# Transformer block: adaptive norm, top-256 sparse attention, gated feed-forward

A Trainium2 kernel in Tile, and a series of changes to it. Each change is traced through the code, then its result is given.

The kernel takes 1024 tokens as eight tiles of 128 rows and forms most large products as three float32r matmuls of high and low parts. Index scores and a threshold search select 256 keys per row; `small_d` handles attention for tiles 0 and 1, and `stages_d` handles tiles 2 to 7 as a software pipeline whose stage offsets are in `LAGS`. TensorE writes PSUM tiles of tag "ps", four of two banks each, and VectorE and ScalarE read them out, mostly into 35 SBUF slots, while GpSimd does side work such as weight splits. `tc.manual_schedule()` keeps the code's order, and waits derived from tile accesses order the engines. A tile's slot returns when its last reader is done, so the order in which stages are emitted decides how many slots are held at once.

## The inputs

The reference program's inputs, by name, type and shape:

~~~text
x: float32 [1, 1024, 1024]
c: float32 [1, 1024]
rel_bias: float32 [32, 8]
a_w_in: float32 [1, 1024, 584]
a_g_cq: float32 [1, 256]
a_g_ckv: float32 [1, 256]
a_w_uq: float32 [1, 256, 1024]
a_w_uk: float32 [1, 8, 128, 256]
a_w_uv: float32 [1, 8, 256, 128]
a_w_qi: float32 [1, 256, 512]
a_w_o: float32 [1, 1024, 1024]
b_w_in: float32 [0, 1024, 3088]
b_w_g2: float32 [0, 16, 512]
b_b_g: float32 [0, 512]
b_g_norm: float32 [0, 1024]
b_w_o: float32 [0, 1024, 1024]
ada_w: float32 [1, 1024, 6144]
ada_b: float32 [1, 6144]
g_mix: float32 [1, 1024]
g_ffn: float32 [1, 1024]
f_w_in: float32 [1, 1024, 5632]
f_conv_w: float32 [1, 3, 2816]
f_conv_b: float32 [1, 2816]
f_w_out: float32 [1, 2816, 1024]
g_final: float32 [1024]
~~~

## The kernel

This version passes the check below. Parts that the changes do not touch are left out, as marked.

~~~python
import heapq
import math
from contextlib import ExitStack
import numpy as np
import concourse.bass as bass
import concourse.tile as tile
from concourse import mybir
F = mybir.dt.float32
R = mybir.dt.float32r
U = mybir.dt.uint32
BF = mybir.dt.bfloat16
AF = mybir.ActivationFunctionType
OP = mybir.AluOpType
T, D, P = 1024, 1024, 128
NT, KD = T // P, D // P
H, HD, RANK = 8, 128, 256
IH, ID = 8, 64
A_IN = 584
NSEL = 256
DFF = 2816
NF = DFF // P
EPS = 1e-6
MASKED = -1.0e30
NEAR = 2 * P
NSLOT = 35
PASSES = 5
FILL_A = 4
FILL_1 = (3, 8, 13, 18, 23, 28)
FILL_2 = (0, 2, 4, 6, 8, 10)
SPLIT = 6
LAGS = ((0, 0), (1, 2), (2, 3), (3, 4))
STEPS_D = (0, 2, 4, 6, 8, 10, 12, 14, 16, 18)
STEEP = 2.0 ** 26
TOPK_STEPS = 26
ADA_AT, ADA_STEP = 10, 0.9
ON_ACT = (5, 7)
WO_AT = (24, 32, 38, 41, 44, 46, 48, 49)
I32 = mybir.dt.int32
LATER = (1.5, 3.0, 1.5)
LEAD = 2
D_LAG = 3
APART = 5
END_DVE = {(1, 0), (1, 1), (3, 0), (3, 1), (5, 0), (5, 1), (7, 1)}
END_LATER = (0.6, 1.9, 0.9, 1.4)
LOAD_AT = (3, 3)
FO_AT = (2, 4, 7)
def body(ctx, tc, a):
    nc = tc.nc
    pe, act, dve, pool = nc.tensor, nc.scalar, nc.vector, nc.gpsimd
    const = ctx.enter_context(tc.tile_pool(name="const", bufs=1))
    big_pool = ctx.enter_context(tc.tile_pool(name="big", bufs=2))
    slots = ctx.enter_context(tc.tile_pool(name="slots", bufs=NSLOT))
    dram = ctx.enter_context(tc.tile_pool(name="dram", bufs=1, space=bass.MemoryType.DRAM))
    ctx.enter_context(tc.manual_schedule())
    psum_ctx = ctx.enter_context(ExitStack())
    psum = psum_ctx.enter_context(tc.tile_pool(name="psum", bufs=4, space=bass.MemoryType.PSUM))
    def big(shape, dt, name):
        return big_pool.tile(shape, dt, name=name, tag="big")
    def slot(shape, dt, name):
        return slots.tile(shape, dt, name=name, tag="slot")
    def bank2(name):
        return psum.tile([P, 1024], F, name=name, tag="ps")
    def col(n, name, dt=F):
        return const.tile([P, n], dt, name=name)
    def cyc(n, name, bufs, dt=F):
        return const.tile([P, n], dt, name=name, tag=name, bufs=bufs)
    def split(dst_h, dst_l, src, low):
        act.copy(dst_h, src)
        low.tensor_tensor(dst_l, src, dst_h.bitcast(F), op=OP.subtract)
    def three(out, lh, ll, rh, rl, first, last):
        pe.matmul(out, lh, rh, start=first, stop=False)
        pe.matmul(out, lh, rl, start=False, stop=False)
        pe.matmul(out, ll, rh, start=False, stop=last)
    def pipelined(units, order):
        depth = max(lag for _, lag in order)
        for r in range(len(units) + depth):
            for s, lag in order:
                if 0 <= r - lag < len(units):
                    units[r - lag][s]()
    small = const.tile([P, 8 + 48 + 16 + 4 + 22 * 4 + 6 + 8], F, name="small")
    nc.sync.dma_start(small, a["small"])
# ... lines 82 to 91 left out
    ident = const.tile([P, P], F, name="ident")
    nc.sync.dma_start(ident, a["ident"])
    misc, misc_end = slot([P, 1024], F, "misc"), [0]
    def mis(n, dt=F):
        o = misc_end[0]
        misc_end[0] = o + n
        v = misc[:, o:o + n]
        return v if dt == F else v.bitcast(dt)
    tri = mis(P)
    ones = const.tile([P, P], F, name="ones")
# ... lines 102 to 106 left out
    def ada_load(m, k):
        w = slot([P, 1024], F, f"ada{m}_{k}")
        nc.sync.dma_start(w, a["ada_w"][k * P:(k + 1) * P, m * D:(m + 1) * D])
        return w
    def ada_step(acc, w, k):
        if k == 0:
            dve.tensor_scalar(acc, w, cond[:, 0:1], None, op0=OP.mult)
        else:
            dve.scalar_tensor_tensor(acc, w, cond[:, k:k + 1], acc, op0=OP.mult, op1=OP.add)
    def ada_cols(acc, m, name):
        ps = bank2("adac")
        for k in range(KD):
            pe.matmul(ps[:, k:k + 1], acc[:, k * P:(k + 1) * P], ones[:, 0:1], start=True, stop=True)
        out = col(8, name)
        dve.tensor_tensor(out, ps[:, 0:8], adab[:, m * 8:(m + 1) * 8], op=OP.add)
        return out
    def ada_row(acc, m, name):
        row = slot([P, 1024], F, name)
        nc.sync.dma_start(row, bass.AP(tensor=a["ada_b"].tensor, offset=a["ada_b"].offset + m * D,
                                       ap=[[0, P], [1, D]]))
        ps = bank2("adar")
        for j in range(2):
            pe.matmul(ps[:, j * 512:(j + 1) * 512], ones, acc[:, j * 512:(j + 1) * 512], start=True, stop=True)
        dve.tensor_tensor(row, ps, row, op=OP.add)
        return row
    def ada_all(m):
        acc = slot([P, 1024], F, f"acc{m}")
        for k in range(KD):
            ada_step(acc, ada_load(m, k), k)
        return acc
    ada = {}
    def ada_piece(m, k):
        if k == 0:
            ada[m] = slot([P, 1024], F, f"acc{m}")
        ada_step(ada[m], ada_load(m, k), k)
    def rstd(ss, n, width, name):
        t = cyc(width, name, 4)
        dve.tensor_scalar(t, ss, 1.0 / n, EPS, op0=OP.mult, op1=OP.add)
        r = cyc(width, name + "r", 4)
        pool.tensor_tensor(r, t, mhalf.to_broadcast([P, width]), op=OP.pow)
        return r
    def bc(cols):
        return cols[:, :, None].to_broadcast([P, cols.shape[-1], P])
    def norm(src):
        ss = cyc(1, "ss", 4)
        xn = slot([P, 1024], F, "xn")
        act.activation(xn, src, AF.Square, accum_out=ss)
        rs = rstd(ss, D, 1, "rx")
        dve.tensor_scalar(xn, src, rs, None, op0=OP.mult)
        return xn
    def modulate_t(xn, amul, shift, out_h, out_l, low):
        ps = bank2("xt")
        for k in range(KD):
            pe.transpose(ps[:, k * P:(k + 1) * P], xn[:, k * P:(k + 1) * P], ident)
        t = slot([P, KD, P], F, "ht")
        dve.tensor_tensor(t, ps.rearrange("p (k t) -> p k t", k=KD), bc(amul), op=OP.mult)
        dve.tensor_tensor(t, t, bc(shift), op=OP.add)
        split(out_h, out_l, t, low)
    x_in, xns, hts = {}, {}, {}
    def load_x(t):
        x_in[t] = slot([P, 1024], F, f"x{t}")
        nc.sync.dma_start(x_in[t], a["x"][t * P:(t + 1) * P, :])
    def to_ht(t):
        ps = bank2("xt")
        for k in range(KD):
            pe.transpose(ps[:, k * P:(k + 1) * P], xns[t][:, k * P:(k + 1) * P], ident)
        hts[t] = slot([P, KD, P], R, "h_h"), slot([P, KD, P], R, "h_l")
        split(*hts[t], ps.rearrange("p (k t) -> p k t", k=KD), dve)
    load_x(0)
    load_x(1)
# ... lines 177 to 195 left out
    for k in range(KD):
        act.activation(win_h[:, k], win[k], AF.Copy, scale=a_m[:, k:k + 1])
        dve.scalar_tensor_tensor(win_l[:, k], win[k], a_m[:, k:k + 1], win_h[:, k].bitcast(F),
                                 op0=OP.mult, op1=OP.subtract)
    acc_sh = slot([P, 1024], F, "acc0")
    sh_row = slot([P, A_IN], F, "shrow")
    def shift_row():
        sh_m = ada_cols(acc_sh, 0, "sh_m")
        part = slot([P, A_IN], F, "part")
        for k in range(KD):
            if k == 0:
                dve.tensor_scalar(part, win[k], sh_m[:, 0:1], None, op0=OP.mult)
            else:
                dve.scalar_tensor_tensor(part, win[k], sh_m[:, k:k + 1], part, op0=OP.mult, op1=OP.add)
        return part
    def shift_row2(part):
        ps = bank2("shr")
        pe.matmul(ps[:, 0:256], ones, part[:, 0:256], start=True, stop=True)
        pe.matmul(ps[:, 512:840], ones, part[:, 256:584], start=True, stop=True)
        act.copy(sh_row[:, 0:256], ps[:, 0:256])
        act.copy(sh_row[:, 256:584], ps[:, 512:840])
    cq_h, cq_l, ck_h, ck_l = {}, {}, {}, {}
    ki_h = slot([P, 1024], R, "kih")
    ki_l = slot([P, 1024], R, "kil")
# ... lines 220 to 223 left out
    def a_mm(t):
        h_h, h_l = hts[t]
        ps_a[t] = ps = bank2("win")
        for o0, c0, n in ((0, 0, 256), (512, 256, 328)):
            for k in range(KD):
                three(ps[:, o0:o0 + n], h_h[:, k], h_l[:, k], win_h[:, k, c0:c0 + n], win_l[:, k, c0:c0 + n],
                      k == 0, k == KD - 1)
    raws = {}
    def a_raw(t):
        ps = ps_a[t]
        raws[t] = raw = slot([P, A_IN], F, "raw")
        if t < 4:
            act.copy(raw[:, 0:256], ps[:, 0:256])
            act.copy(raw[:, 256:584], ps[:, 512:840])
        else:
            dve.tensor_tensor(raw[:, 0:256], ps[:, 0:256], sh_row[:, 0:256], op=OP.add)
            dve.tensor_tensor(raw[:, 256:584], ps[:, 512:840], sh_row[:, 256:584], op=OP.add)
# ... lines 241 to 258 left out
    def a_ct(t):
# ... lines 260 to 276 left out
        dve.tensor_tensor(ki_l[:, ts], pt[:, 512:640], ki_h[:, ts].bitcast(F), op=OP.subtract)
    def load_w2(src, c0, name):
        w = slot([P, 2, 512], F, name)
        nc.sync.dma_start(w, src.rearrange("(k p) n -> p k n", p=P)[:, :, c0:c0 + 512])
        wh = slot([P, 2, 512], R, name + "h")
        wl = slot([P, 2, 512], R, name + "l")
        split(wh, wl, w, pool)
        return wh, wl
    w_now = {}
    def prep(key):
        name, g = key
        w_now[key] = load_w2(a[name], g * 512, f"{name}{g}")
    wq = []
    def early():
        wq.extend(load_w2(a["a_w_qi"], 0, "wqi"))
        prep(("w_uv", 0))
        prep(("w_uv", 1))
# ... lines 294 to 296 left out
    def a_in(t):
        if t < NT:
            xns[t] = norm(x_in[t])
# ... lines 300 to 339 left out
    a_mm(7)
    a_ct(3)
    a_norm(5)
    a_raw(6)
    kt = big([P, H, T], F, "kt")
    vv = big([P, NT, H * HD], F, "vv")
    wq_h, wq_l = wq
    def unit_kq(name, g, h, dst, ch, cl, scale):
        wh, wl = w_now[name, g]
        ps = bank2("kp")
        for hf in range(2):
            for k in range(2):
                three(ps[:, hf * 512:(hf + 1) * 512], wh[:, k, h * P:(h + 1) * P], wl[:, k, h * P:(h + 1) * P],
                      ch[hf][:, k], cl[hf][:, k], k == 0, k == 1)
        if scale:
            act.activation(dst, ps, AF.Copy, scale=scale)
        else:
            act.copy(dst, ps)
    def unit_v(g, t):
        wh, wl = w_now["w_uv", g]
        ps = bank2("vp")
        for j in range(2):
            hf, o = divmod(t + j, 4)
            for k in range(2):
                sl = slice(o * P, (o + 1) * P)
                three(ps[:, j * 512:(j + 1) * 512], ck_h[hf][:, k, sl], ck_l[hf][:, k, sl],
                      wh[:, k], wl[:, k], k == 0, k == 1)
        act.copy(vv[:, t:t + 2, g * 512:(g + 1) * 512], ps.rearrange("p (j n) -> p j n", j=2))
    qt = {}
    fill = []
    for t0 in (0, 4):
        for g in range(2):
            for t in (t0, t0 + 2):
                fill.append((("w_uv", g), lambda g=g, t=t: unit_v(g, t)))
    for g in range(2):
        for h in range(4):
            fill.append((("w_ukt", g), lambda g=g, h=h: unit_kq("w_ukt", g, h, kt[:, 4 * g + h], ck_h, ck_l, None)))
    for g in range(2):
        for h in range(4):
            fill.append((("w_uq", g), lambda g=g, h=h: unit_kq("w_uq", g, h, qt[4 * g + h], cq_h, cq_l, HD ** -0.5)))
    keys = [("w_uv", 0), ("w_uv", 1), ("w_ukt", 0), ("w_ukt", 1), ("w_uq", 0), ("w_uq", 1)]
    def run_fill():
        key, f = fill.pop(0)
        f()
        i = keys.index(key)
        if all(k != key for k, _ in fill) and i + 3 < len(keys):
            prep(keys[i + 3])
    qi = [slot([P, 1024], R, f"qi{h}") for h in range(IH)]
    def q_idx(hf):
        t0 = 256 if hf == 0 else 0
        for j in range(4):
            ps = bank2("qi")
            ta, tb = qi[2 * j], qi[2 * j + 1]
            o = ps[:, t0:512]
            for k in range(2):
                three(o, wq_h[:, k, j * P:(j + 1) * P], wq_l[:, k, j * P:(j + 1) * P],
                      cq_h[hf][:, k, t0:], cq_l[hf][:, k, t0:], k == 0, k == 1)
            v = slice(hf * 512 + t0, hf * 512 + 512)
            act.copy(ta[0:64, v], o[0:64])
            act.copy(tb[64:128, v], o[64:128])
            dve.tensor_tensor(ta[64:128, v], o[0:64], ta[0:64, v].bitcast(F), op=OP.subtract)
            dve.tensor_tensor(tb[0:64, v], o[64:128], tb[64:128, v].bitcast(F), op=OP.subtract)
    relb = slot([32, H], F, "relb")
    nc.sync.dma_start(relb, a["rel_bias"])
    oneh = slot([32, 384], F, "oneh")
    nc.sync.dma_start(oneh, a["onehot"])
    ps = bank2("rb")
    pe.matmul(ps[0:H, 0:384], relb, oneh, start=True, stop=True)
    line = slot([H, 384], F, "line")
    act.copy(line, ps[0:H, 0:384])
    skew = dram.tile([H, P, 384], F, name="skew")
    nc.sync.dma_start(skew, line[:, None, :].to_broadcast([H, P, 384]))
    a_ct(4)
    q_idx(0)
    a_norm(6)
    a_raw(7)
# ... lines 416 to 425 left out
    order = slot([P, 1024], F, "order")
    nc.sync.dma_start(order, bass.AP(tensor=a["order"].tensor, offset=a["order"].offset, ap=[[0, P], [1, T]]))
    score = {}
    def b_unit(t, h):
        n = (t + 1) * P
        n2 = max(n - 512, 256) if n > 512 else 0
        sc = score[t]
        ps = bank2("ix")
        q = qi[h][:, t * P:(t + 1) * P]
        for c0, w in ((0, min(n, 512)), (512, n2)):
            if w:
                pe.matmul(ps[:, c0:c0 + w], q, ki_h[:, c0:c0 + w], start=True, stop=False)
                pe.matmul(ps[:, c0:c0 + w], q, ki_l[:, c0:c0 + w], start=False, stop=True)
        rl = slot([P, 1024], F, "rl")
        act.activation(rl[:, :n], ps[:, :n], AF.Relu, scale=w_abs[:, t, h:h + 1])
        dve.scalar_tensor_tensor(sc[:, :n], rl[:, :n], w_sgn[:, t, h:h + 1], (sc if h else order)[:, :n],
                                 op0=OP.mult, op1=OP.add)
        if h == IH - 1:
            dve.tensor_tensor(sc[:, t * P:n], sc[:, t * P:n], tri, op=OP.add)
    def b_pair(t):
        score[t] = slot([P, 1024], F, f"score{t}")
        score[t + 1] = slot([P, 1024], F, f"score{t + 1}")
        return [lambda h=h, u=u: b_unit(u, h) for h in range(IH) for u in (t, t + 1)]
    def exact(tiles, thr):
        m = len(tiles)
        b = mis(m, U)
        cand = mis(m, U)
# ... lines 453 to 457 left out
        def count(op, lim):
            for i, t in enumerate(tiles):
                n = (t + 1) * P
                s = lim if isinstance(lim, float) else lim[:, i:i + 1]
                dve.tensor_scalar(eq[:, :n], score[t][:, :n], s, 0.0, op0=op, op1=OP.add,
                                  accum_out=cnt[:, i:i + 1])
        count(OP.is_ge, 0.0)
        dve.tensor_scalar(b.bitcast(I32), cnt, float(NSEL), -1.0, op0=OP.is_ge, op1=OP.add)
# ... lines 466 to 483 left out
    def topk(tiles, passes):
# ... lines 485 to 514 left out
        def count(out, share=False):
            if share:
                dve.tensor_scalar(nthr, thr, -1.0, None, op0=OP.mult)
                for i, t in enumerate(tiles):
                    if t in ON_ACT:
                        n = (t + 1) * P
                        jk = slot([P, 1024], F, "jk")
                        act.activation(jk[:, :n], score[t][:, :n], AF.Sign, bias=nthr[:, i:i + 1],
                                       accum_out=out[:, i:i + 1])
            for i, t in enumerate(tiles):
                n = (t + 1) * P
                if not (share and t in ON_ACT):
                    dve.tensor_scalar(junks[i % 2][:, :n], score[t][:, :n], thr[:, i:i + 1], 0.0, op0=OP.is_ge, op1=OP.add,
                                      accum_out=out[:, i:i + 1])
                    yield
            if share:
                for i, t in enumerate(tiles):
                    if t in ON_ACT:
                        n = (t + 1) * P
                        dve.tensor_scalar(out[:, i:i + 1], out[:, i:i + 1], 0.5, n / 2.0, op0=OP.mult, op1=OP.add)
        def wide(mask):
            return mask[:, None, :].to_broadcast([P, 2, m])
# ... lines 537 to 565 left out
        for i, t in enumerate(tiles):
            n = (t + 1) * P
            pen = slot([P, 1024], F, "pen")
            act.activation(pen[:, :n], score[t][:, :n], AF.Relu, scale=steep[:, i:i + 1], bias=t2[:, i:i + 1])
            dve.scalar_tensor_tensor(pen[:, :n], score[t][:, :n], sg[:, i:i + 1], pen[:, :n],
                                     op0=OP.mult, op1=OP.subtract)
# ... lines 572 to 574 left out
        for i in range(m):
            j8 = j8s[i % 2]
            dve.scalar_tensor_tensor(j8, iota8, rank[:, i:i + 1], best[:, i], op0=OP.is_equal, op1=OP.mult,
                                     accum_out=thr[:, i:i + 1])
        dve.tensor_tensor(thr, thr, sg, op=OP.mult)
        yield from count(cnt)
# ... lines 581 to 584 left out
        tot = const.tile([1, 1], F, name="tk_tot", tag="tk_tot")
        pool.tensor_reduce(out=tot, in_=bads, axis=mybir.AxisListType.C, op=OP.add)
        toti = const.tile([1, 1], I32, name="tk_toti", tag="tk_toti")
# ... lines 588 to 597 left out
    nc.sync.dma_start(dens, a["dens"])
    o_sb = {}
    po_t = {}
    rsum_t = {}
    mns, near = {}, []
    def load_near():
        for i in range(2):
            near.append(slot([P, 4, NEAR], F, f"near{i}"))
            nc.sync.dma_start(near[i], bass.AP(tensor=skew.tensor, offset=skew.offset + 4 * i * P * 384 + 127,
                                               ap=[[383, P], [P * 384, 4], [1, NEAR]]))
    def make_mn(t, i):
        mns[t, i] = mn = slot([P, 4, NEAR], F, "mn")
        nb = near[i]
        if t < 2:
            if t == 1:
                pool.tensor_copy(mn[:, :, :P], nb[:, :, :P])
            j0 = 0 if t == 0 else P
            pool.tensor_tensor(mn[:, :, j0:j0 + P], nb[:, :, P:], tri[:, None, :].to_broadcast([P, 4, P]), op=OP.add)
        else:
            n = (t + 1) * P
            pool.tensor_tensor(mn, nb, score[t][:, None, n - NEAR:n].to_broadcast([P, 4, NEAR]), op=OP.add)
    def small_d(h):
        st = {}
        at = ((0, 0, P), (1, P, 2 * P))
        def qk():
            st["ps"] = ps = bank2("sm")
            for t, c0, n in at:
                pe.matmul(ps[:, c0:c0 + n], qt[h][:, t * P:t * P + P], kt[:, h, 0:n], start=True, stop=True)
            st["lg"] = lg = slot([P, 1024], F, "lg")
            mx = cyc(2, "mx", 4)
            st["rs"] = rs = cyc(4, "rsm", 4)
            for t, c0, n in at:
                dve.tensor_tensor_reduce(out=lg[:, c0:c0 + n], in0=ps[:, c0:c0 + n],
                                         in1=mns[t, h // 4][:, h % 4, :n], scale=-1.0,
                                         scalar=3.0e38, op0=OP.add, op1=OP.min, accum_out=mx[:, t:t + 1])
            for t, c0, n in at:
                act.activation(lg[:, c0:c0 + n], lg[:, c0:c0 + n], AF.Exp, bias=mx[:, t:t + 1], scale=-1.0,
                               accum_out=rs[:, t:t + 1])
            if h == 0:
                for t in range(2):
                    o_sb[t] = slot([P, H, HD], F, f"o{t}")
        def tr():
            for k in range(3):
                pe.transpose(st["ps"][:, 512 + k * P:512 + (k + 1) * P], st["lg"][:, k * P:(k + 1) * P], ident)
            act.copy(st["lg"][:, 512:896], st["ps"][:, 512:896])
            dve.reciprocal(st["rs"][:, 2:4], st["rs"][:, 0:2])
        def pv():
            for t, c0, n in at:
                po = st["ps"][:, t * P:t * P + HD]
                for k in range(t + 1):
                    pe.matmul(po, st["lg"][:, 512 + c0 + k * P:512 + c0 + (k + 1) * P],
                              vv[:, k, h * HD:(h + 1) * HD], start=k == 0, stop=k == t)
                act.activation(o_sb[t][:, h], po, AF.Copy, scale=st["rs"][:, 2 + t:3 + t])
        return qk, tr, pv
    def interleave(work, gen, steps, first=0):
        done = 0
        for i, f in enumerate(work):
            f()
            while gen is not None and done < (i + 1 - first) * steps / (len(work) - first):
                done += 1
                if next(gen, 0) == 0:
                    gen = None
        return gen
    def drain(gen):
        if gen is not None:
            for _ in gen:
                pass
    smalls = [small_d(h) for h in range(H)]
    def emit(h, stage):
        return [smalls[h][stage]] if 0 <= h < H else []
    def with_fills(work, at):
        out = []
        for i, f in enumerate(work):
            out += [f] + [run_fill] * at.count(i)
        return out
    for f in with_fills(b_pair(2) + b_pair(4), FILL_1):
        f()
    search = topk(tuple(range(2, SPLIT)), PASSES)
    work = with_fills(b_pair(6), FILL_2)
    nfill = 16 - FILL_A - len(FILL_1) - len(FILL_2)
    def make_small():
        for h in range(H):
            qt[h] = slot([P, T], F, f"q{h}")
        load_near()
        for t in range(2):
            for i in range(2):
                make_mn(t, i)
    work += [run_fill] * nfill + [make_small]
    for h in range(H + 3):
        work += [run_fill] * (h < H)
        work += emit(h - 1, 0)
        work += emit(h - 2, 1)
        work += emit(h - 3, 2)
    drain(interleave(work, search, TOPK_STEPS))
    def stages_d(t, h):
        n = (t + 1) * P
        nn = min(n, NEAR)
        far = n - nn
        st = {}
        def qk():
            pl = bank2("l")
            for c0 in range(0, n, 512):
                w = min(512, n - c0)
                pe.matmul(pl[:, c0:c0 + w], qt[h][:, t * P:(t + 1) * P], kt[:, h, c0:c0 + w], start=True, stop=True)
            mn = mns[t, h // 4][:, h % 4]
            lg = slot([P, 1024], F, "lg")
            st["lg"] = lg
            mx = cyc(2, "mx", 4)
            dve.tensor_tensor_reduce(out=lg[:, far:n], in0=pl[:, far:n], in1=mn[:, :nn], scale=-1.0, scalar=3.0e38,
                                     op0=OP.add, op1=OP.min, accum_out=mx[:, 0:1])
            m = mx[:, 0:1]
            if far:
                dve.tensor_tensor_reduce(out=lg[:, :far], in0=pl[:, :far], in1=score[t][:, :far], scale=-1.0,
                                         scalar=mx[:, 0:1], op0=OP.add, op1=OP.min, accum_out=mx[:, 1:2])
                m = mx[:, 1:2]
            if h == 0:
                rsum_t[t] = cyc(H, "rsum", 4)
            act.activation(lg[:, :n], lg[:, :n], AF.Exp, bias=m, scale=-1.0, accum_out=rsum_t[t][:, h:h + 1])
        def tr():
            lg = st["lg"]
            pt = bank2("pt")
            for k in range(t + 1):
                pe.transpose(pt[:, k * P:(k + 1) * P], lg[:, k * P:(k + 1) * P], ident)
            st["p"] = slot([P, 1024], F, "ptb")
            act.copy(st["p"][:, :n], pt[:, :n])
        def pv():
            if h == 0:
                po_t[t] = bank2("o")
            po = po_t[t]
            for k in range(t + 1):
                pe.matmul(po[:, h * HD:(h + 1) * HD], st["p"][:, k * P:(k + 1) * P], vv[:, k, h * HD:(h + 1) * HD],
                          start=k == 0, stop=k == t)
        def fin():
            if h == H - 1:
                po = po_t[t]
                rinv = cyc(H, "rinv", 2)
                dve.reciprocal(rinv, rsum_t[t])
                o_sb[t] = slot([P, H, HD], F, f"o{t}")
                dve.tensor_tensor(o_sb[t], po.rearrange("p (h v) -> p h v", h=H),
                                  rinv[:, :, None].to_broadcast([P, H, HD]), op=OP.mult)
        return [qk, tr, pv, fin]
    units = [stages_d(t, h) for t in range(2, NT) for h in range(H)]
    wo = []
    def prep_wo(gt_m):
        k = len(wo)
        w = slot([P, 1024], F, f"wo{k}")
        nc.sync.dma_start(w, a["w_o"][k * P:(k + 1) * P, :])
        pool.tensor_tensor(w, w, gt_m, op=OP.mult)
        wh = slot([P, 1024], R, f"woh{k}")
        wl = slot([P, 1024], R, f"wol{k}")
        split(wh, wl, w, pool)
        wo.append((wh, wl))
    side = {}
    def at(r, f):
        side.setdefault(r, []).append(f)
    r = ADA_AT
    for m, nm in ((2, "gt_m"), (3, "sh_f"), (4, "sc_f"), (5, "gt_f")):
        for k in range(KD):
            at(int(r), lambda m=m, k=k: ada_piece(m, k))
            r += ADA_STEP
        done = ada_row if m in (2, 5) else ada_cols
        at(int(r) + 3, lambda m=m, nm=nm, done=done: ada.__setitem__(nm, done(ada[m], m, nm)))
    for r in WO_AT:
        at(r, lambda: prep_wo(ada["gt_m"]))
    for t in range(NT):
        for i in range(2):
            if t >= 2:
                at(max(0, 8 * (t - 2) + 4 * i - 6), lambda t=t, i=i: make_mn(t, i))
    search = topk(tuple(range(SPLIT, NT)), PASSES)
    for r in range(len(units) + LAGS[-1][1]):
        if search is not None and r in STEPS_D:
            for _ in range(STEPS_D.count(r)):
                next(search, 0)
        if r == max(STEPS_D) + 1:
            drain(search)
            search = None
        for f in side.get(r, []):
            f()
        for s, lag in LAGS:
            if 0 <= r - lag < len(units):
                units[r - lag][s]()
    a_f = col(8, "a_f")
    dve.scalar_tensor_tensor(a_f, ada["sc_f"], 1.0, gffn, op0=OP.add, op1=OP.mult)
    ada["a_f"] = a_f
    sh_f = ada["sh_f"]
    x1 = {}
    x_r = {}
    hm = {}
    ost, xn1 = {}, {}
    def load_xr(t):
        x_r[t] = slot([P, 1024], F, f"xr{t}")
        nc.sync.dma_start(x_r[t], a["x"][t * P:(t + 1) * P, :])
    def w0(t):
        if t == 0:
            load_xr(0)
        if t + 1 < NT:
            load_xr(t + 1)
        pt = bank2("ot")
        for k in range(KD):
            pe.transpose(pt[:, k * P:(k + 1) * P], o_sb[t][:, k], ident)
        o_h = slot([P, KD, P], R, "o_h")
        o_l = slot([P, KD, P], R, "o_l")
        ost[t] = o_h, o_l
        split(o_h, o_l, pt.rearrange("p (k t) -> p k t", k=KD), dve)
    def w1(t):
        o_h, o_l = ost[t]
        ps = bank2("wo")
        for j in range(2):
            js = slice(j * 512, (j + 1) * 512)
            for k in range(KD):
                three(ps[:, js], o_h[:, k], o_l[:, k], wo[k][0][:, js], wo[k][1][:, js], k == 0, k == KD - 1)
        x1[t] = x_r[t]
        dve.tensor_tensor(x1[t], ps, x_r[t], op=OP.add)
        xn1[t] = norm(x1[t])
    comb = {}
    def comb_big(names):
        t = big([P, 4, 4, 512], R, "comb")
        for i, nm in enumerate(names):
            h, l = t[:, 2 * i], t[:, 2 * i + 1]
            comb[nm] = (lambda k, h=h: h[:, k]), (lambda k, l=l: l[:, k]), h, l
    def w2a(t, halves):
        hf, o = divmod(t, 4)
        hm[t] = g = slot([P, KD, P], F, f"hm{t}")
        for k in range(KD):
            pe.transpose(halves[k // 4][:, k % 4], xn1[t][:, k * P:(k + 1) * P], ident)
        for i in range(2):
            ks = slice(4 * i, 4 * i + 4)
            dve.tensor_tensor(g[:, ks], halves[i], bc(ada["a_f"][:, ks]), op=OP.mult)
        dve.tensor_tensor(g, g, bc(sh_f), op=OP.add)
    def w2b(t):
        hf, o = divmod(t, 4)
        g = hm[t]
        plain, other = ("b11", "s4") if hf == 0 else ("b22", "s3")
        sl = slice(o * P, (o + 1) * P)
        base = g[:, 4 * hf:4 * hf + 4]
        ph, plo = comb[plain][2][:, :, sl], comb[plain][3][:, :, sl]
        act.copy(ph, base)
        oh, olo = comb[other][2][:, :, sl], comb[other][3][:, :, sl]
        diff = slot([P, 4, P], F, "diff")
        dve.tensor_tensor(diff, g[:, 4 - 4 * hf:8 - 4 * hf], base, op=OP.subtract)
        act.copy(oh, diff)
        pool.tensor_tensor(plo, base, ph.bitcast(F), op=OP.subtract)
        pool.tensor_tensor(olo, diff, oh.bitcast(F), op=OP.subtract)
    raw, pair, fo = {}, {}, {}
    def load_up(c, j):
        raw[c, j] = w = slot([P, 2, 4, P], F, f"fw{c}_{j}")
        nc.sync.dma_start(w, a["f_w_in"][c, :, j].rearrange("p (h k m) -> p h k m", h=2, k=4))
    def blk(n, k):
        return n, k
# ... lines 847 to 856 left out
    def prep_sum(c, i):
        b0, b1, op, _ = prods[i]
        pair[c, i] = None
        if b1 is None:
            wsum[c, i] = raw[c, b0[0]][:, b0[1]]
        else:
            wsum[c, i] = ring[:, nsum[0] % 2]
            nsum[0] += 1
            pool.tensor_tensor(wsum[c, i], raw[c, b0[0]][:, b0[1]], raw[c, b1[0]][:, b1[1]], op=op)
    def prep_split(c, i):
        if (c, i) not in pair:
            prep_sum(c, i)
        pair[c, i] = w = slot([P, 2, 4, P], R, f"pr{c}_{i}")
        split(w[:, 0], w[:, 1], wsum[c, i], pool)
    def load_down(c):
        fo[c] = [slot([P, 1024], F, f"fo{c}")]
        nc.sync.dma_start(fo[c][0], a["f_w_out"][c * P:(c + 1) * P, :])
    def scale_down(c):
        pool.tensor_tensor(fo[c][0], fo[c][0], ada["gt_f"], op=OP.mult)
    def prep_down(c):
        w = fo[c][0]
        wh = slot([P, 1024], R, f"foh{c}")
        wl = slot([P, 1024], R, f"fol{c}")
        split(wh, wl, w, pool)
        fo[c] = wh, wl
    ut, vt, st, gs, bank_of = {}, {}, {}, {}, {}
    def bank(name):
        return banks.tile([P, 512], F, name=name, tag="bk")
    def product(c, i):
        bank_of[c, i] = ps = bank(f"m{i}")
        w = pair[c, i]
        rh, rl = comb[prods[i][3]][:2]
        for k in range(4):
            three(ps, w[:, 0, k], w[:, 1, k], rh(k), rl(k), k == 0, k == 3)
    lo_t, hi_t = slice(0, 512), slice(512, 1024)
    def after(c, i):
# ... lines 893 to 914 left out
            def taps():
                dve.scalar_tensor_tensor(s[:, 1:], u[:, :T - 1], cw[1], s[:, 1:], op0=OP.mult, op1=OP.add)
                dve.scalar_tensor_tensor(s[:, 2:], u[:, :T - 2], cw[0], s[:, 2:], op0=OP.mult, op1=OP.add)
                act.activation(s, s, AF.Gelu)
            later(LATER[0], taps)
        elif i == 6:
            v = vt[c]
            dve.tensor_tensor(v[:, hi_t], m, v[:, hi_t], op=OP.add)
            def gate():
                s = st[c]
                dve.tensor_tensor(s, s, v, op=OP.mult)
                g_h = slot([P, T], R, "g_h")
                act.copy(g_h, s)
                def low():
                    g_l = slot([P, T], R, "g_l")
                    dve.tensor_tensor(g_l, s, g_h.bitcast(F), op=OP.subtract)
                    gs[c] = g_h, g_l
                later(LATER[2], low)
            later(LATER[1], gate)
    def down_unit(cs, t, j):
        ps = bank("dn")
        js = slice(j * 512, (j + 1) * 512)
        tt = slice(t * P, (t + 1) * P)
        for c in cs:
            three(ps, gs[c][0][:, tt], gs[c][1][:, tt], fo[c][0][:, js], fo[c][1][:, js], c == cs[0], c == cs[-1])
        dve.tensor_tensor(x1[t][:, js], ps, x1[t][:, js], op=OP.add)
    clock, events, serial = [0.0], [], [0]
    def later(dt, f):
        serial[0] += 1
        heapq.heappush(events, (clock[0] + dt, serial[0], f))
    def on_pe(dur, f):
        while events and events[0][0] <= clock[0]:
            heapq.heappop(events)[2]()
        f()
        clock[0] += dur
    fin = {}
    def square(t, j):
        if j == 0:
            fin[t] = slot([P, 1024], F, "y"), slot([P, 1024], F, "sq"), cyc(2, "ss2", 4), cyc(2, "rc", 4), cyc(2, "rcr", 4)
        y, sq, ss, m, _ = fin[t]
        js = slice(j * 512, (j + 1) * 512)
        act.activation(sq[:, js], x1[t][:, js], AF.Square, scale=D ** -0.5, accum_out=ss[:, j:j + 1])
        if (t, j) not in END_DVE:
            pool.tensor_tensor(y[:, js], x1[t][:, js], gfin[:, js], op=OP.mult)
    def finish(t):
        y, _, ss, m, rs = fin[t]
        pool.tensor_scalar(m[:, 0:1], ss[:, 0:1], ss[:, 1:2], EPS, op0=OP.add, op1=OP.add)
        pool.tensor_tensor(rs[:, 0:1], m[:, 0:1], mhalf, op=OP.pow)
        def scale():
            whole = t < NT - 1
            for js in [slice(0, D)] if whole else [slice(0, 512), slice(512, D)]:
                if (t, js.stop // 512 - 1) in END_DVE:
                    dve.scalar_tensor_tensor(y[:, js], x1[t][:, js], rs[:, 0:1], gfin[:, js], op0=OP.mult, op1=OP.mult)
                else:
                    act.activation(y[:, js], y[:, js], AF.Copy, scale=rs[:, 0:1])
                (nc.sync if whole or js.start else nc.scalar).dma_start(a["out"][t * P:(t + 1) * P, js], y[:, js])
        later(END_LATER[2 + t % 2], scale)
    comb_big(("b11", "s4"))
    comb_big(("b22", "s3"))
    for r in range(NT):
        w0(r)
        if r == NT - 2:
            load_up(0, 1)
        if r == NT - 1:
            ring = slot([P, 2, 4, P], F, "ring")
            prep_split(0, 0)
            prep_sum(0, 1)
            prep_split(0, 1)
        if r >= 1:
            w1(r - 1)
        if r >= 2:
            pt = bank2("xt").rearrange("p (i k t) -> p i k t", i=2, k=4)
            w2a(r - 2, [pt[:, 0], pt[:, 1]])
            w2b(r - 2)
    w1(NT - 1)
    psum_ctx.close()
    banks = ctx.enter_context(tc.tile_pool(name="banks", bufs=8, space=bass.MemoryType.PSUM))
    def two_banks():
        return [bank("xt").rearrange("p (k t) -> p k t", k=4) for _ in range(2)]
    sums = {}
    terms = {"s1": (0, 4), "s7": (4, 4), "s6": (0, 0)}
    def sum_tile(nm, o):
        if o == 0:
            sums[nm] = [slot([P, 2, 512], F, f"{nm}s{i}") for i in range(2)]
        sl = slice(o * P, (o + 1) * P)
        x, y = terms[nm]
        for i in range(2):
            dve.tensor_tensor(sums[nm][i][:, :, sl], hm[o][:, x + 2 * i:x + 2 * i + 2],
                              hm[4 + o][:, y + 2 * i:y + 2 * i + 2], op=OP.add)
    def sum_split(nm):
        h, lo = [], []
        for i in range(2):
            h.append(slot([P, 2, 512], R, f"{nm}h{i}"))
            lo.append(slot([P, 2, 512], R, f"{nm}l{i}"))
            act.copy(h[i], sums[nm][i])
            dve.tensor_tensor(lo[i], sums[nm][i], h[i].bitcast(F), op=OP.subtract)
        comb[nm] = (lambda k: h[k // 2][:, k % 2]), (lambda k: lo[k // 2][:, k % 2])
    load_up(1, 1)
    w2a(NT - 2, two_banks())
    product(0, 0)
    load_up(0, 0)
# ... lines 1016 to 1023 left out
    product(0, 1)
    w2a(NT - 1, two_banks())
    product(1, 0)
    after(0, 1)
# ... lines 1028 to 1060 left out
    def run_plan(now):
        while plan and plan[0][0] <= now:
            _, _, f, arg = plan.pop(0)
            f(*arg)
    def steps(p):
        c, i = seq[p]
        q = p + LEAD
        for n in range(p, min(q + 2, len(seq))):
            if seq[n] not in summed:
                summed.add(seq[n])
                prep_sum(*seq[n])
        for n in range(p, min(q + 1, len(seq))):
            if seq[n] not in prepared:
                prepared.add(seq[n])
                prep_split(*seq[n])
        run_plan(7 * c + i)
# ... lines 1077 to 1106 left out
def _constants():
    dist = 255 - np.arange(384)
    n = np.maximum(dist, 0)
    ratio = np.log(np.maximum(n, 1).astype(np.float32) / np.float32(16)) / np.float32(math.log(8.0))
    large = np.minimum(16 + (ratio * 16).astype(np.int32), 31)
    bucket = np.where(n < 16, n, large)
    hot = (np.arange(32)[:, None] == bucket[None, :]).astype(np.float32)
    hot[31] -= 1.0
    tri = np.where(np.arange(P)[None, :] > np.arange(P)[:, None], MASKED, 0.0).astype(np.float32)
    return {"ident": np.eye(P, dtype=np.float32), "tri": tri, "onehot": hot, "dens": _quantiles()[1],
            "order": (-1.2e-38 * (1 + np.arange(T))).astype(np.float32)}
def _quantiles():
    n = (np.arange(2, NT)[None, :] * P + np.arange(P)[:, None] + 1).astype(np.float64)
    lo, hi = np.full(n.shape, -6.0), np.full(n.shape, 6.0)
    erf = np.vectorize(math.erf)
    for _ in range(50):
        mid = (lo + hi) / 2
        above = 0.5 * (1 - erf(mid / math.sqrt(2.0))) * n > NSEL
        lo, hi = np.where(above, mid, lo), np.where(above, hi, mid)
    d = n * np.exp(-lo * lo / 2) / math.sqrt(2 * math.pi)
    return lo.astype(np.float32), d.astype(np.float32)
def _arrays(i):
    c = np.ascontiguousarray
    def cols(v, n):
        return v.reshape(n, P).T
    small = np.concatenate([
# ... lines 1133 to 1135 left out
        np.tile(np.arange(8, dtype=np.float32), (P, 1))], axis=1)
# ... lines 1137 to 1148 left out
def kernel(**inputs):
    import concourse.bacc as bacc
    from concourse.bass_utils import run_bass_kernel_spmd
    arrays = _arrays({k: np.asarray(v) for k, v in inputs.items()})
    nc = bacc.Bacc("TRN2", target_bir_lowering=False, num_devices=1)
    aps = {k: nc.dram_tensor(f"in_{k}", v.shape, mybir.dt.from_np(v.dtype), kind="ExternalInput").ap()
           for k, v in arrays.items()}
    aps["out"] = nc.dram_tensor("out_0", (T, D), F, kind="ExternalOutput").ap()
    with tile.TileContext(nc) as tc, ExitStack() as ctx:
        body(ctx, tc, aps)
    r = run_bass_kernel_spmd(nc, [{f"in_{k}": v for k, v in arrays.items()}], core_ids=[0])
    return r.results[0]["out_0"].reshape(1, T, D)
~~~

## The check

Each version is built for the chip and then run in the instruction-level simulator with its race detector on. The run must end, and the outputs must be finite and agree with the reference within bounds. A version can fail by a data race (a PSUM bank conflict among them), a semaphore race, a deadlock, NaN or inf, wrong values, a read of memory that it has not written, or a refusal by the build. The simulator fills memory that was never written with NaN and refuses most reads of bytes that still belong to an earlier tile. Tile gives a tile its slot at its first write; tiles of one tag take their slots in the order in which the code first writes them, while other ready work may be reordered; a deadlock over slots is found when the kernel is built.

## Change 1, to the kernel above

~~~diff
--- before.py
+++ after.py
@@ -53,13 +53,15 @@
     dram = ctx.enter_context(tc.tile_pool(name="dram", bufs=1, space=bass.MemoryType.DRAM))
     ctx.enter_context(tc.manual_schedule())
     psum_ctx = ctx.enter_context(ExitStack())
-    psum = psum_ctx.enter_context(tc.tile_pool(name="psum", bufs=4, space=bass.MemoryType.PSUM))
+    psum = psum_ctx.enter_context(tc.tile_pool(name="psum", bufs=3, space=bass.MemoryType.PSUM))
     def big(shape, dt, name):
         return big_pool.tile(shape, dt, name=name, tag="big")
     def slot(shape, dt, name):
         return slots.tile(shape, dt, name=name, tag="slot")
     def bank2(name):
         return psum.tile([P, 1024], F, name=name, tag="ps")
+    def bank1(name):
+        return psum.tile([P, 512], F, name=name, tag="one", bufs=2)
     def col(n, name, dt=F):
         return const.tile([P, n], dt, name=name)
     def cyc(n, name, bufs, dt=F):
@@ -114,7 +116,7 @@
         else:
             dve.scalar_tensor_tensor(acc, w, cond[:, k:k + 1], acc, op0=OP.mult, op1=OP.add)
     def ada_cols(acc, m, name):
-        ps = bank2("adac")
+        ps = bank1("adac")
         for k in range(KD):
             pe.matmul(ps[:, k:k + 1], acc[:, k * P:(k + 1) * P], ones[:, 0:1], start=True, stop=True)
         out = col(8, name)
@@ -154,14 +156,6 @@
         rs = rstd(ss, D, 1, "rx")
         dve.tensor_scalar(xn, src, rs, None, op0=OP.mult)
         return xn
-    def modulate_t(xn, amul, shift, out_h, out_l, low):
-        ps = bank2("xt")
-        for k in range(KD):
-            pe.transpose(ps[:, k * P:(k + 1) * P], xn[:, k * P:(k + 1) * P], ident)
-        t = slot([P, KD, P], F, "ht")
-        dve.tensor_tensor(t, ps.rearrange("p (k t) -> p k t", k=KD), bc(amul), op=OP.mult)
-        dve.tensor_tensor(t, t, bc(shift), op=OP.add)
-        split(out_h, out_l, t, low)
     x_in, xns, hts = {}, {}, {}
     def load_x(t):
         x_in[t] = slot([P, 1024], F, f"x{t}")
@@ -388,7 +382,7 @@
     def q_idx(hf):
         t0 = 256 if hf == 0 else 0
         for j in range(4):
-            ps = bank2("qi")
+            ps = bank1("qi")
             ta, tb = qi[2 * j], qi[2 * j + 1]
             o = ps[:, t0:512]
             for k in range(2):
@@ -403,7 +397,7 @@
     nc.sync.dma_start(relb, a["rel_bias"])
     oneh = slot([32, 384], F, "oneh")
     nc.sync.dma_start(oneh, a["onehot"])
-    ps = bank2("rb")
+    ps = bank1("rb")
     pe.matmul(ps[0:H, 0:384], relb, oneh, start=True, stop=True)
     line = slot([H, 384], F, "line")
     act.copy(line, ps[0:H, 0:384])
@@ -721,20 +715,21 @@
             st["p"] = slot([P, 1024], F, "ptb")
             act.copy(st["p"][:, :n], pt[:, :n])
         def pv():
-            if h == 0:
-                po_t[t] = bank2("o")
-            po = po_t[t]
+            if h % 4 == 0:
+                po_t[t, h // 4] = bank1("o")
+            po = po_t[t, h // 4][:, h % 4 * HD:(h % 4 + 1) * HD]
             for k in range(t + 1):
-                pe.matmul(po[:, h * HD:(h + 1) * HD], st["p"][:, k * P:(k + 1) * P], vv[:, k, h * HD:(h + 1) * HD],
+                pe.matmul(po, st["p"][:, k * P:(k + 1) * P], vv[:, k, h * HD:(h + 1) * HD],
                           start=k == 0, stop=k == t)
         def fin():
-            if h == H - 1:
-                po = po_t[t]
-                rinv = cyc(H, "rinv", 2)
-                dve.reciprocal(rinv, rsum_t[t])
+            if h == 0:
                 o_sb[t] = slot([P, H, HD], F, f"o{t}")
-                dve.tensor_tensor(o_sb[t], po.rearrange("p (h v) -> p h v", h=H),
-                                  rinv[:, :, None].to_broadcast([P, H, HD]), op=OP.mult)
+            if h % 4 == 3:
+                h4 = slice(h - 3, h + 1)
+                rinv = cyc(4, "rinv", 4)
+                dve.reciprocal(rinv, rsum_t[t][:, h4])
+                dve.tensor_tensor(o_sb[t][:, h4], po_t[t, h // 4].rearrange("p (h v) -> p h v", h=4),
+                                  rinv[:, :, None].to_broadcast([P, 4, HD]), op=OP.mult)
         return [qk, tr, pv, fin]
     units = [stages_d(t, h) for t in range(2, NT) for h in range(H)]
     wo = []
@@ -983,8 +978,7 @@
         if r >= 1:
             w1(r - 1)
         if r >= 2:
-            pt = bank2("xt").rearrange("p (i k t) -> p i k t", i=2, k=4)
-            w2a(r - 2, [pt[:, 0], pt[:, 1]])
+            w2a(r - 2, [bank1("xt").rearrange("p (k t) -> p k t", k=4) for _ in range(2)])
             w2b(r - 2)
     w1(NT - 1)
     psum_ctx.close()
~~~

The change cuts the "ps" PSUM tag to three two-bank tiles, adds two one-bank "one" tiles through bank1, moves several users to it, splits each "o" accumulator into two four-head halves, and drops the unused modulate_t. Two things are to be checked: whether three "ps" slots cover the "sm" tiles plus a fill, and whether two "one" slots cover both "o" halves and "adac".

Three "ps" tiles of two banks and two "one" tiles of one bank take 6 + 2 = 8 banks, as many as four "ps" tiles took. In iteration h of `for h in range(H + 3):` the fill comes first, when heads h - 3 and h - 2 hold one "sm" tile each. Its "kp" takes the third slot, and `act.activation(dst, ps, AF.Copy, scale=scale)` gives it back without needing a later stage. `emit(h - 1, 0)` takes that slot, and `emit(h - 3, 2)` frees one for the next fill. Three slots cover this. In the stages_d loop "l", "pt" and "adar" are each read out without waiting on a later stage, so three slots do there too.

Under `LAGS`, "o" half j is written from round 4j + 3 and read by fin in round 4j + 7. The pv that opens half j + 1 precedes that fin in the same round, so two halves meet there, in two slots and under separate keys `po_t[t, h // 4]`. "adac" is emitted before a round's stages, when one half at most is open, and its reader, the add into `out`, waits on no later stage. Two slots cover this.

Verdict: it passes the check.

Result: the version passed the check.

## Change 2, to the kernel above

This one passes the check and is taken as given; some later changes start from it.

~~~diff
--- before.py
+++ after.py
@@ -28,7 +28,6 @@
 FILL_1 = (3, 8, 13, 18, 23, 28)
 FILL_2 = (0, 2, 4, 6, 8, 10)
 SPLIT = 6
-LAGS = ((0, 0), (1, 2), (2, 3), (3, 4))
 STEPS_D = (0, 2, 4, 6, 8, 10, 12, 14, 16, 18)
 STEEP = 2.0 ** 26
 TOPK_STEPS = 26
@@ -616,38 +615,32 @@
         else:
             n = (t + 1) * P
             pool.tensor_tensor(mn, nb, score[t][:, None, n - NEAR:n].to_broadcast([P, 4, NEAR]), op=OP.add)
-    def small_d(h):
+    def small_d(t, h):
+        n = (t + 1) * P
         st = {}
-        at = ((0, 0, P), (1, P, 2 * P))
         def qk():
             st["ps"] = ps = bank2("sm")
-            for t, c0, n in at:
-                pe.matmul(ps[:, c0:c0 + n], qt[h][:, t * P:t * P + P], kt[:, h, 0:n], start=True, stop=True)
+            pe.matmul(ps[:, 0:n], qt[h][:, t * P:n], kt[:, h, 0:n], start=True, stop=True)
             st["lg"] = lg = slot([P, 1024], F, "lg")
             mx = cyc(2, "mx", 4)
-            st["rs"] = rs = cyc(4, "rsm", 4)
-            for t, c0, n in at:
-                dve.tensor_tensor_reduce(out=lg[:, c0:c0 + n], in0=ps[:, c0:c0 + n],
-                                         in1=mns[t, h // 4][:, h % 4, :n], scale=-1.0,
-                                         scalar=3.0e38, op0=OP.add, op1=OP.min, accum_out=mx[:, t:t + 1])
-            for t, c0, n in at:
-                act.activation(lg[:, c0:c0 + n], lg[:, c0:c0 + n], AF.Exp, bias=mx[:, t:t + 1], scale=-1.0,
-                               accum_out=rs[:, t:t + 1])
+            dve.tensor_tensor_reduce(out=lg[:, :n], in0=ps[:, :n], in1=mns[t, h // 4][:, h % 4, :n], scale=-1.0,
+                                     scalar=3.0e38, op0=OP.add, op1=OP.min, accum_out=mx[:, 0:1])
+            rs = cyc(2, "rsm", 4)
+            act.activation(lg[:, :n], lg[:, :n], AF.Exp, bias=mx[:, 0:1], scale=-1.0, accum_out=rs[:, 0:1])
+            st["rs"] = rs
             if h == 0:
-                for t in range(2):
-                    o_sb[t] = slot([P, H, HD], F, f"o{t}")
+                o_sb[t] = slot([P, H, HD], F, f"o{t}")
         def tr():
-            for k in range(3):
+            for k in range(t + 1):
                 pe.transpose(st["ps"][:, 512 + k * P:512 + (k + 1) * P], st["lg"][:, k * P:(k + 1) * P], ident)
-            act.copy(st["lg"][:, 512:896], st["ps"][:, 512:896])
-            dve.reciprocal(st["rs"][:, 2:4], st["rs"][:, 0:2])
+            act.copy(st["lg"][:, 512:512 + n], st["ps"][:, 512:512 + n])
+            dve.reciprocal(st["rs"][:, 1:2], st["rs"][:, 0:1])
         def pv():
-            for t, c0, n in at:
-                po = st["ps"][:, t * P:t * P + HD]
-                for k in range(t + 1):
-                    pe.matmul(po, st["lg"][:, 512 + c0 + k * P:512 + c0 + (k + 1) * P],
-                              vv[:, k, h * HD:(h + 1) * HD], start=k == 0, stop=k == t)
-                act.activation(o_sb[t][:, h], po, AF.Copy, scale=st["rs"][:, 2 + t:3 + t])
+            po = st["ps"][:, 0:HD]
+            for k in range(t + 1):
+                pe.matmul(po, st["lg"][:, 512 + k * P:512 + (k + 1) * P], vv[:, k, h * HD:(h + 1) * HD],
+                          start=k == 0, stop=k == t)
+            act.activation(o_sb[t][:, h], po, AF.Copy, scale=st["rs"][:, 1:2])
         return qk, tr, pv
     def interleave(work, gen, steps, first=0):
         done = 0
@@ -662,9 +655,9 @@
         if gen is not None:
             for _ in gen:
                 pass
-    smalls = [small_d(h) for h in range(H)]
+    smalls = [[small_d(t, h) for t in range(2)] for h in range(H)]
     def emit(h, stage):
-        return [smalls[h][stage]] if 0 <= h < H else []
+        return [smalls[h][t][stage] for t in range(2)] if 0 <= h < H else []
     def with_fills(work, at):
         out = []
         for i, f in enumerate(work):
@@ -683,11 +676,11 @@
             for i in range(2):
                 make_mn(t, i)
     work += [run_fill] * nfill + [make_small]
-    for h in range(H + 3):
+    for h in range(H + 2):
+        work += emit(h - 2, 2)
         work += [run_fill] * (h < H)
         work += emit(h - 1, 0)
-        work += emit(h - 2, 1)
-        work += emit(h - 3, 2)
+        work += emit(h - 1, 1)
     drain(interleave(work, search, TOPK_STEPS))
     def stages_d(t, h):
         n = (t + 1) * P
@@ -764,7 +757,7 @@
             if t >= 2:
                 at(max(0, 8 * (t - 2) + 4 * i - 6), lambda t=t, i=i: make_mn(t, i))
     search = topk(tuple(range(SPLIT, NT)), PASSES)
-    for r in range(len(units) + LAGS[-1][1]):
+    for r in range(len(units) + 3):
         if search is not None and r in STEPS_D:
             for _ in range(STEPS_D.count(r)):
                 next(search, 0)
@@ -773,7 +766,7 @@
             search = None
         for f in side.get(r, []):
             f()
-        for s, lag in LAGS:
+        for s, lag in ((0, 0), (1, 1), (2, 2), (3, 3)):
             if 0 <= r - lag < len(units):
                 units[r - lag][s]()
     a_f = col(8, "a_f")
~~~

## Change 3, on top of change 2

~~~diff
--- before.py
+++ after.py
@@ -676,11 +676,11 @@
             for i in range(2):
                 make_mn(t, i)
     work += [run_fill] * nfill + [make_small]
-    for h in range(H + 2):
-        work += emit(h - 2, 2)
+    for h in range(H + 3):
         work += [run_fill] * (h < H)
         work += emit(h - 1, 0)
-        work += emit(h - 1, 1)
+        work += emit(h - 2, 1)
+        work += emit(h - 3, 2)
     drain(interleave(work, search, TOPK_STEPS))
     def stages_d(t, h):
         n = (t + 1) * P
~~~

The change spreads the per-tile small_d stages over three iterations, with qk at h - 1, tr at h - 2 and pv at h - 3, and lengthens the loop to H + 3. Two things are to be checked: whether the four "rsm" buffers cover every st["rs"] from qk to pv, and whether four "ps" slots cover the "sm" tiles open at once plus a fill.

Each head has two small_d units, so `emit(h - 1, 0)` opens two "rsm" and two "sm" tiles, and pv, the last reader of both, now comes two iterations later. At head 2's qk in iteration 3, heads 0 and 1 still hold four "rsm" tiles, all that `rs = cyc(2, "rsm", 4)` provides, and a fifth is wanted. That is a fault, but `work += [run_fill] * (h < H)` stands ahead of that qk in the same iteration, so the fill is met first.

Head 0's qk ran in iteration 1 and head 1's in iteration 2, so 2 + 2 = 4 "sm" tiles hold all four "ps" slots when iteration 3 begins. The fill's `ps = bank2("kp")` needs a fifth. The first slot to return is one of head 0's, after the activation in its pv, which `emit(h - 3, 2)` places behind the fill. The TensorE page of the Trainium skill states that matmuls start in program order, so pv's matmuls cannot pass the fill's. The fill waits for pv and pv waits behind the fill: a deadlock.

Verdict: it deadlocks.

Result: the version deadlocked.

~~~text
DeadlockException: Deadlock detected!
Tile kp_1984 (needed by I-1985, InstMatmult from kernel.py::70) is waiting for a slot of tag 'ps' of pool 'psum' (bufs=4); all of that tag's slots are held by sm_1917, sm_1925, sm_1962, sm_1969.
If the tiles on a line above must be live at the same time, raise bufs= for their tag or give some of them another tag.
  line 1150, in kernel: with tile.TileContext(nc) as tc, ExitStack() as ctx:
~~~

## Change 4, on top of change 1

~~~diff
--- before.py
+++ after.py
@@ -340,25 +340,25 @@
     wq_h, wq_l = wq
     def unit_kq(name, g, h, dst, ch, cl, scale):
         wh, wl = w_now[name, g]
-        ps = bank2("kp")
         for hf in range(2):
+            ps = bank1("kp")
             for k in range(2):
-                three(ps[:, hf * 512:(hf + 1) * 512], wh[:, k, h * P:(h + 1) * P], wl[:, k, h * P:(h + 1) * P],
+                three(ps, wh[:, k, h * P:(h + 1) * P], wl[:, k, h * P:(h + 1) * P],
                       ch[hf][:, k], cl[hf][:, k], k == 0, k == 1)
-        if scale:
-            act.activation(dst, ps, AF.Copy, scale=scale)
-        else:
-            act.copy(dst, ps)
+            half_t = dst[:, hf * 512:(hf + 1) * 512]
+            if scale:
+                act.activation(half_t, ps, AF.Copy, scale=scale)
+            else:
+                act.copy(half_t, ps)
     def unit_v(g, t):
         wh, wl = w_now["w_uv", g]
-        ps = bank2("vp")
-        for j in range(2):
-            hf, o = divmod(t + j, 4)
+        for u in (t, t + 1):
+            ps = bank1("vp")
+            hf, o = divmod(u, 4)
             for k in range(2):
                 sl = slice(o * P, (o + 1) * P)
-                three(ps[:, j * 512:(j + 1) * 512], ck_h[hf][:, k, sl], ck_l[hf][:, k, sl],
-                      wh[:, k], wl[:, k], k == 0, k == 1)
-        act.copy(vv[:, t:t + 2, g * 512:(g + 1) * 512], ps.rearrange("p (j n) -> p j n", j=2))
+                three(ps, ck_h[hf][:, k, sl], ck_l[hf][:, k, sl], wh[:, k], wl[:, k], k == 0, k == 1)
+            act.copy(vv[:, u, g * 512:(g + 1) * 512], ps)
     qt = {}
     fill = []
     for t0 in (0, 4):
@@ -610,38 +610,32 @@
         else:
             n = (t + 1) * P
             pool.tensor_tensor(mn, nb, score[t][:, None, n - NEAR:n].to_broadcast([P, 4, NEAR]), op=OP.add)
-    def small_d(h):
+    def small_d(t, h):
+        n = (t + 1) * P
         st = {}
-        at = ((0, 0, P), (1, P, 2 * P))
         def qk():
             st["ps"] = ps = bank2("sm")
-            for t, c0, n in at:
-                pe.matmul(ps[:, c0:c0 + n], qt[h][:, t * P:t * P + P], kt[:, h, 0:n], start=True, stop=True)
+            pe.matmul(ps[:, 0:n], qt[h][:, t * P:n], kt[:, h, 0:n], start=True, stop=True)
             st["lg"] = lg = slot([P, 1024], F, "lg")
             mx = cyc(2, "mx", 4)
-            st["rs"] = rs = cyc(4, "rsm", 4)
-            for t, c0, n in at:
-                dve.tensor_tensor_reduce(out=lg[:, c0:c0 + n], in0=ps[:, c0:c0 + n],
-                                         in1=mns[t, h // 4][:, h % 4, :n], scale=-1.0,
-                                         scalar=3.0e38, op0=OP.add, op1=OP.min, accum_out=mx[:, t:t + 1])
-            for t, c0, n in at:
-                act.activation(lg[:, c0:c0 + n], lg[:, c0:c0 + n], AF.Exp, bias=mx[:, t:t + 1], scale=-1.0,
-                               accum_out=rs[:, t:t + 1])
+            dve.tensor_tensor_reduce(out=lg[:, :n], in0=ps[:, :n], in1=mns[t, h // 4][:, h % 4, :n], scale=-1.0,
+                                     scalar=3.0e38, op0=OP.add, op1=OP.min, accum_out=mx[:, 0:1])
+            rs = cyc(2, "rsm", 4)
+            act.activation(lg[:, :n], lg[:, :n], AF.Exp, bias=mx[:, 0:1], scale=-1.0, accum_out=rs[:, 0:1])
+            st["rs"] = rs
             if h == 0:
-                for t in range(2):
-                    o_sb[t] = slot([P, H, HD], F, f"o{t}")
+                o_sb[t] = slot([P, H, HD], F, f"o{t}")
         def tr():
-            for k in range(3):
+            for k in range(t + 1):
                 pe.transpose(st["ps"][:, 512 + k * P:512 + (k + 1) * P], st["lg"][:, k * P:(k + 1) * P], ident)
-            act.copy(st["lg"][:, 512:896], st["ps"][:, 512:896])
-            dve.reciprocal(st["rs"][:, 2:4], st["rs"][:, 0:2])
+            act.copy(st["lg"][:, 512:512 + n], st["ps"][:, 512:512 + n])
+            dve.reciprocal(st["rs"][:, 1:2], st["rs"][:, 0:1])
         def pv():
-            for t, c0, n in at:
-                po = st["ps"][:, t * P:t * P + HD]
-                for k in range(t + 1):
-                    pe.matmul(po, st["lg"][:, 512 + c0 + k * P:512 + c0 + (k + 1) * P],
-                              vv[:, k, h * HD:(h + 1) * HD], start=k == 0, stop=k == t)
-                act.activation(o_sb[t][:, h], po, AF.Copy, scale=st["rs"][:, 2 + t:3 + t])
+            po = st["ps"][:, 0:HD]
+            for k in range(t + 1):
+                pe.matmul(po, st["lg"][:, 512 + k * P:512 + (k + 1) * P], vv[:, k, h * HD:(h + 1) * HD],
+                          start=k == 0, stop=k == t)
+            act.activation(o_sb[t][:, h], po, AF.Copy, scale=st["rs"][:, 1:2])
         return qk, tr, pv
     def interleave(work, gen, steps, first=0):
         done = 0
@@ -656,9 +650,9 @@
         if gen is not None:
             for _ in gen:
                 pass
-    smalls = [small_d(h) for h in range(H)]
+    smalls = [[small_d(t, h) for t in range(2)] for h in range(H)]
     def emit(h, stage):
-        return [smalls[h][stage]] if 0 <= h < H else []
+        return [smalls[h][t][stage] for t in range(2)] if 0 <= h < H else []
     def with_fills(work, at):
         out = []
         for i, f in enumerate(work):
~~~

The change makes unit_kq and unit_v work in one-bank halves from bank1, and splits small_d into one unit per tile and head without altering the loop that emits its stages. Two things are to be checked: whether the "kp" and "vp" halves together fill all of dst and vv, and whether three "ps" slots cover the "sm" tiles open between qk and pv.

unit_kq writes `half_t = dst[:, hf * 512:(hf + 1) * 512]` for hf 0 and 1, columns 0 to 1023 of a 1024-column row. unit_v writes `vv[:, u, g * 512:(g + 1) * 512]` for u = t and t + 1; the fills name t = 0, 2, 4, 6 with g = 0, 1, so all of `vv` is covered. Each half is read by its own ScalarE copy, which waits on no later unit, so two "one" slots serve them.

Each head now has two units, and each keeps its "sm" tile from qk to pv. In iteration 1 `emit(h - 1, 0)` opens two for head 0. In iteration 2 head 1's first unit takes the third and last "ps" slot, and its second unit needs a fourth. The first release is head 0's pv, which `emit(h - 3, 2)` places in iteration 3. Matmuls start in program order, as the Trainium skill's TensorE page states, so that pv stands behind the waiting qk, and the qk waits for it: a deadlock. "rsm" would also lack a fifth buffer, but only at iteration 3's qk.

Verdict: it deadlocks.

Result: the version deadlocked.

~~~text
DeadlockException: Deadlock detected!
Tile sm_2007 (needed by I-2008, InstMatmult from kernel.py::618) is waiting for a slot of tag 'ps' of pool 'psum' (bufs=3); all of that tag's slots are held by sm_1953, sm_1961, sm_2000.
If the tiles on a line above must be live at the same time, raise bufs= for their tag or give some of them another tag.
  line 1145, in kernel: with tile.TileContext(nc) as tc, ExitStack() as ctx:
~~~

## Change 5, on top of change 2

~~~diff
--- before.py
+++ after.py
@@ -28,6 +28,7 @@
 FILL_1 = (3, 8, 13, 18, 23, 28)
 FILL_2 = (0, 2, 4, 6, 8, 10)
 SPLIT = 6
+LAGS = ((0, 0), (1, 2), (2, 3), (3, 4))
 STEPS_D = (0, 2, 4, 6, 8, 10, 12, 14, 16, 18)
 STEEP = 2.0 ** 26
 TOPK_STEPS = 26
@@ -676,11 +677,11 @@
             for i in range(2):
                 make_mn(t, i)
     work += [run_fill] * nfill + [make_small]
-    for h in range(H + 2):
-        work += emit(h - 2, 2)
+    for h in range(H + 3):
         work += [run_fill] * (h < H)
         work += emit(h - 1, 0)
-        work += emit(h - 1, 1)
+        work += emit(h - 2, 1)
+        work += emit(h - 3, 2)
     drain(interleave(work, search, TOPK_STEPS))
     def stages_d(t, h):
         n = (t + 1) * P
@@ -757,7 +758,7 @@
             if t >= 2:
                 at(max(0, 8 * (t - 2) + 4 * i - 6), lambda t=t, i=i: make_mn(t, i))
     search = topk(tuple(range(SPLIT, NT)), PASSES)
-    for r in range(len(units) + 3):
+    for r in range(len(units) + LAGS[-1][1]):
         if search is not None and r in STEPS_D:
             for _ in range(STEPS_D.count(r)):
                 next(search, 0)
@@ -766,7 +767,7 @@
             search = None
         for f in side.get(r, []):
             f()
-        for s, lag in ((0, 0), (1, 1), (2, 2), (3, 3)):
+        for s, lag in LAGS:
             if 0 <= r - lag < len(units):
                 units[r - lag][s]()
     a_f = col(8, "a_f")
~~~

The change staggers qk, tr and pv of the per-tile small_d units over three iterations, and brings back LAGS, with its longer lags, for the stages_d loop. Two things are to be checked: whether four "ps" slots cover the "sm" tiles open between qk and pv plus a fill, and whether "o", "l" and "pt" fit those slots under LAGS.

Each qk opens one "sm" tile per unit, two per head, kept until pv. Head 0's qk is in iteration 1, head 1's in iteration 2, and head 0's pv in iteration 3 through `emit(h - 3, 2)`. Iteration 3 opens with `work += [run_fill] * (h < H)`, when 2 + 2 = 4 "sm" tiles hold every "ps" slot, and `ps = bank2("kp")` needs a fifth. A slot returns only after head 0's pv, whose matmuls follow the fill's; the Trainium skill's TensorE page has matmuls start in program order. The fill waits for pv, and pv cannot pass the fill: a deadlock. The four "rsm" buffers fall short too, but only at head 2's qk, behind that fill.

In the stages_d loop, the next "o" opens in the round whose fin reads the old one, pv before fin. That round holds two "o", one "l" and one "pt", four slots, and "l" and "pt" are read without waiting on fin. `LAGS` fits, but the schedule stops in the small_d loop before reaching it.

Verdict: it deadlocks.

Result: the version deadlocked.

~~~text
DeadlockException: Deadlock detected!
Tile kp_1984 (needed by I-1985, InstMatmult from kernel.py::71) is waiting for a slot of tag 'ps' of pool 'psum' (bufs=4); all of that tag's slots are held by sm_1917, sm_1925, sm_1962, sm_1969.
If the tiles on a line above must be live at the same time, raise bufs= for their tag or give some of them another tag.
  line 1151, in kernel: with tile.TileContext(nc) as tc, ExitStack() as ctx:
~~~

## Change 6, on top of change 1

~~~diff
--- before.py
+++ after.py
@@ -340,25 +340,25 @@
     wq_h, wq_l = wq
     def unit_kq(name, g, h, dst, ch, cl, scale):
         wh, wl = w_now[name, g]
-        ps = bank2("kp")
         for hf in range(2):
+            ps = bank1("kp")
             for k in range(2):
-                three(ps[:, hf * 512:(hf + 1) * 512], wh[:, k, h * P:(h + 1) * P], wl[:, k, h * P:(h + 1) * P],
+                three(ps, wh[:, k, h * P:(h + 1) * P], wl[:, k, h * P:(h + 1) * P],
                       ch[hf][:, k], cl[hf][:, k], k == 0, k == 1)
-        if scale:
-            act.activation(dst, ps, AF.Copy, scale=scale)
-        else:
-            act.copy(dst, ps)
+            half_t = dst[:, hf * 512:(hf + 1) * 512]
+            if scale:
+                act.activation(half_t, ps, AF.Copy, scale=scale)
+            else:
+                act.copy(half_t, ps)
     def unit_v(g, t):
         wh, wl = w_now["w_uv", g]
-        ps = bank2("vp")
-        for j in range(2):
-            hf, o = divmod(t + j, 4)
+        for u in (t, t + 1):
+            ps = bank1("vp")
+            hf, o = divmod(u, 4)
             for k in range(2):
                 sl = slice(o * P, (o + 1) * P)
-                three(ps[:, j * 512:(j + 1) * 512], ck_h[hf][:, k, sl], ck_l[hf][:, k, sl],
-                      wh[:, k], wl[:, k], k == 0, k == 1)
-        act.copy(vv[:, t:t + 2, g * 512:(g + 1) * 512], ps.rearrange("p (j n) -> p j n", j=2))
+                three(ps, ck_h[hf][:, k, sl], ck_l[hf][:, k, sl], wh[:, k], wl[:, k], k == 0, k == 1)
+            act.copy(vv[:, u, g * 512:(g + 1) * 512], ps)
     qt = {}
     fill = []
     for t0 in (0, 4):
@@ -716,8 +716,8 @@
             act.copy(st["p"][:, :n], pt[:, :n])
         def pv():
             if h % 4 == 0:
-                po_t[t, h // 4] = bank1("o")
-            po = po_t[t, h // 4][:, h % 4 * HD:(h % 4 + 1) * HD]
+                po_t[t] = bank1("o")
+            po = po_t[t][:, h % 4 * HD:(h % 4 + 1) * HD]
             for k in range(t + 1):
                 pe.matmul(po, st["p"][:, k * P:(k + 1) * P], vv[:, k, h * HD:(h + 1) * HD],
                           start=k == 0, stop=k == t)
@@ -728,7 +728,7 @@
                 h4 = slice(h - 3, h + 1)
                 rinv = cyc(4, "rinv", 4)
                 dve.reciprocal(rinv, rsum_t[t][:, h4])
-                dve.tensor_tensor(o_sb[t][:, h4], po_t[t, h // 4].rearrange("p (h v) -> p h v", h=4),
+                dve.tensor_tensor(o_sb[t][:, h4], po_t[t].rearrange("p (h v) -> p h v", h=4),
                                   rinv[:, :, None].to_broadcast([P, 4, HD]), op=OP.mult)
         return [qk, tr, pv, fin]
     units = [stages_d(t, h) for t in range(2, NT) for h in range(H)]
~~~

The change makes unit_kq and unit_v work in one-bank halves from bank1, and keys the half-width "o" accumulators in po_t by t alone rather than by t and h // 4. Two things are to be checked: whether two "one" slots cover the "kp" and "vp" halves alongside other bank1 users, and whether po_t[t] in fin names the tile holding that fin's four heads.

Each "kp" or "vp" half is written by its matmuls and read by one ScalarE copy, which waits on no later unit. "qi" and "rb" are likewise read straight after their matmuls, and the fills end before the stages_d loop opens an "o" half. Two "one" slots cover these users.

Within a round the stages run in the order of `LAGS`, pv with lag 3 before fin with lag 4. For t = 2, round 7 runs pv for head 4 and then fin for head 3. That pv has h % 4 == 0, so `po_t[t] = bank1("o")` replaces the entry for heads 0 to 3 and writes columns 0 to 127 of the new tile. fin then reads `po_t[t].rearrange("p (h v) -> p h v", h=4)`, all 512 columns, from the new tile. Columns 128 to 511 await heads 5, 6 and 7; their bytes still belong to the "kp" half that held the slot, since the next "adac" comes after round 10. The simulator refuses that read. A chip would also be wrong: heads 0 to 3 would get head 4's sums and stale data.

Verdict: it reads memory that it has not written, or goes out of bounds.

Result: the version read memory that it had not written, or went out of bounds.

~~~text
RuntimeError: Attempt to read data for psum tensor o_2728 (id: 156) accessed memory that's potentially conflicting with
  - kp_2221 (line 64, 
~~~
